# A change to a kernel

A Trainium2 kernel in Tile. Each change is traced through the code before it is run; then its result is given, and at the end why.

## The inputs

From the reference program:

~~~python
D_MODEL = 1024
BATCH = 1
SEQ = 256
DEPTH = 2
N_MEM = 256
RMS_EPS = 1e-6
MAX_POS_OFFSET = 1024
MASK_VALUE = -1e30
SSM_GROUPS = 32
SSM_GROUP_CH = 16
SSM_WIDTH = SSM_GROUPS * SSM_GROUP_CH
SSM_STATE = 64
MLA_HEADS = 8
MLA_Q_RANK = 512
MLA_KV_RANK = 256
MLA_NOPE = 64
MLA_ROPE = 32
MLA_V = 64
MLA_WIDTH = MLA_HEADS * MLA_V
ROPE_THETA = 10000.0
Q_BLOCK = 128
HG_HEADS = 4
HG_DK = 128
HG_DV = 128
HG_WIDTH = HG_HEADS * HG_DK
HG_CHUNK = 64
X_HEADS = 4
X_HEAD_DIM = 128
X_WIDTH = X_HEADS * X_HEAD_DIM
D_FF = -(-(8 * D_MODEL) // (3 * 256)) * 256
N_BRANCH = 3
IN_SPLITS = [SSM_WIDTH, MLA_Q_RANK, MLA_KV_RANK, MLA_ROPE,
             HG_HEADS * HG_DK, HG_HEADS * HG_DK, HG_HEADS * HG_DV, HG_HEADS * HG_DV,
             N_BRANCH * D_MODEL]
D_IN = sum(IN_SPLITS)
HEAD_DIM = 64
A_HEADS = 8
A_KV = 1
A_WINDOW = 128
A_QBLOCK = 128
B_HEADS = 8
B_KV = 2
CMP_LEN = 32
CMP_STRIDE = 16
CMP_HIDDEN = 256
SLC_LEN = 64
SLC_TOPN = 8
WIN_LEN = 512
B_QBLOCK = 128
C_HEADS = 16
def setup_inputs(seed=0):
    out = dict(first_inputs(seed))
    for name, value in second_inputs(seed + 1).items():
        if name != "x":
            out[name + "_2"] = value
    return out
def setup_inputs(seed=0):
    import zlib
    import numpy as np
    out = dict(_drawn_inputs(seed))
    spreads = {}
    factors = {'ssm_lam_re': 64.0,
     'ssm_lam_im': 3.712,
     'ssm_b_re': 5.275,
     'ssm_b_im': 5.169,
     'ssm_c_re': 5.256,
     'ssm_c_im': 5.194,
     'ssm_log_step': 3.943,
     'mla_q_norm': 8.0,
     'mla_kv_norm': 4.61,
     'norm_cross': 7.441,
     'norm_mem': 4.862,
     'b_ada_2': 8.0,
     'norm_g_2': 8.0,
     'a_sinks_2': 22.211,
     'cmp_pe_k_2': 8.0,
     'cmp_w1_k_2': 5.437,
     'cmp_w2_k_2': 5.116,
     'cmp_pe_v_2': 8.0,
     'final_g_2': 7.38}
    for name, (base, spread) in spreads.items():
        noise = np.random.default_rng([zlib.crc32(name.encode()), seed]).standard_normal(out[name].shape)
        drawn = base * np.exp(spread * noise) if base else spread * noise
        out[name] = __import__('jax').numpy.asarray(drawn.astype(out[name].dtype))
    for name, factor in factors.items():
        out[name] = (out[name] * factor).astype(out[name].dtype)
    return out
~~~

## The kernel

This version passes the check below. Parts that the changes do not touch are left out, as marked.

~~~python
import math
from contextlib import ExitStack
import numpy as np
import concourse.bass as bass
import concourse.tile as tile
from concourse import mybir
F32 = mybir.dt.float32
F32R = mybir.dt.float32r
BF16 = mybir.dt.bfloat16
I32 = mybir.dt.int32
AF = mybir.ActivationFunctionType
ALU = mybir.AluOpType
AX = mybir.AxisListType
PSUM = bass.MemoryType.PSUM
P = 128
NT = 2
D = 1024
EPS = 1e-6
NEG = -1e30
# ... lines 20 to 44 left out
    masks = np.concatenate([np.where(i[None, :] > i[:, None], NEG, 0.0), np.where(i[None, :] <= i[:, None], NEG, 0.0),
                            cm.reshape(P, -1)], 1).astype(np.float32)
# ... lines 47 to 81 left out
    tm = np.zeros((P, 9, P), np.float32)
# ... lines 83 to 109 left out
    main, _, tm, lm, masks = constants()
# ... lines 111 to 115 left out
        u, ql, kv, kr, hq, hf, hi, hg, gt = [w[:, edges[i]:edges[i + 1]] for i in range(9)]
# ... lines 117 to 139 left out
        br, bi = (a[n][l].transpose(1, 0, 2) for n in ("ssm_b_re", "ssm_b_im"))
# ... lines 141 to 154 left out
    qa, ka, va, za, qb, kc, vc, ks, vs, kw, vw, gb, zb = [e[:, sz[i]:sz[i + 1]] for i in range(13)]
# ... lines 156 to 173 left out
class Net:
    def __init__(self, ctx, tc, A, dbg=None):
        self.tc, self.nc, self.A, self.dbg = tc, tc.nc, A, dbg or {}
        self.cat = constants()[1]
        mk = lambda n, b, **k: ctx.enter_context(tc.tile_pool(name=n, bufs=b, **k))
# ... lines 179 to 185 stand in the diff
    def t(self, shape, tag, dtype=F32, bufs=1, pool=None):
        self.n += 1
        return (pool or self.wk).tile(list(shape), dtype, name=f"{tag}_{self.n}", tag=tag, bufs=bufs)
    def s(self, slot, shape, dtype=F32):
        w = {"E": 2048, "G": 1024, "M": 1024, "H": 512, "B": 512, "Q": 256}[slot[0]]
        n = int(np.prod(shape[1:]))
        assert n <= w, (slot, shape)
        t = self.t([P, w], slot, dtype)[:shape[0], :n]
        if len(shape) == 2:
            return t
        names = "abcd"[:len(shape) - 1]
        return t.rearrange(f"p ({' '.join(names)}) -> p {' '.join(names)}", **dict(zip(names, shape[1:])))
    def ps(self, pool, shape, tag):
        self.n += 1
        return pool.tile(list(shape), F32, name=f"{tag}_{self.n}", tag=tag)
    def accb(self, shape=(P, 512)):
        return self.ps(self.acc, shape, "acc")
    def trb(self, shape=(P, 512)):
# ... lines 204 to 209 stand in the diff
    def dump(self, name, ap):
        if name in self.dbg:
            self.nc.gpsimd.dma_start(self.dbg[name], ap)
    def bcast(self, name, n, tag, bufs=1):
# ... lines 214 to 217 left out
        nc, A = self.nc, self.A
# ... lines 219 to 227 left out
        nc, A = self.nc, self.A
# ... lines 229 to 232 left out
        b = self.cp.tile([P, 512], BF16, name="maskb")
        nc.vector.tensor_copy(b, mraw)
        self.maskb = {"causal": b[:, :P], "swa": b[:, P:2 * P], "cmp": b[:, 2 * P:]}
    def setup_hgrn(self):
        nc, A = self.nc, self.A
        self.tm = self.cp.tile([P, 9, P], F32R, name="tm")
        tm = self.tm.rearrange("p l q -> p (l q)")
# ... lines 240 to 249 left out
    def piece(self, src, cw, nk):
        nc = self.nc
        raw = self.t([P, 512], "raw", pool=self.rawp, bufs=None)[:, :nk * cw].rearrange("p (k c) -> p k c", k=nk)
        nc.sync.dma_start(raw, src)
        hi = self.t([P, 512], "whi", F32R, pool=self.hip, bufs=None)[:, :nk * cw].rearrange("p (k c) -> p k c", k=nk)
        nc.scalar.copy(hi, raw)
        lo = self.t([P, 512], "wlo", F32R, pool=self.lop, bufs=None)[:, :nk * cw].rearrange("p (k c) -> p k c", k=nk)
        nc.vector.tensor_sub(lo, raw, hi)
        return hi, lo
    def pieces(self, name, c, kt):
        W = self.A[name]
        cw = W.shape[3]
        return [(k, min(PK, kt - k), cw, W[c][:, k:k + min(PK, kt - k), :]) for k in range(0, kt, PK)]
    def mm3(self, ps, l, r, first, last):
        nc = self.nc
        nc.tensor.matmul(ps, l[0], r[0], start=first, stop=False)
        nc.tensor.matmul(ps, l[0], r[1], start=False, stop=False)
# ... lines 267 to 284 stand in the diff
        nc = self.nc
        w = parts[0].shape[1]
        r = self.t([P, w], tag, bufs=2)
        if len(parts) > 1:
            nc.gpsimd.tensor_add(r, parts[0], parts[1])
            src = r
        else:
            src = parts[0]
        nc.gpsimd.tensor_scalar(r, src, 1.0 / n, EPS, op0=ALU.mult, op1=ALU.add)
        r2 = self.t([P, w], tag + "b", bufs=2)
        nc.gpsimd.tensor_tensor(r2, r, self.nhalf[:, :w], op=ALU.pow)
        return r2
    def ssq(self, src, tag):
        n = src.shape[1]
        s = self.t([P, 1], tag, bufs=2)
        j = self.t([P, 512], "junk", BF16)
        self.nc.scalar.activation(j[:, :n], src, AF.Square, accum_out=s)
        return s
    def transT(self, src, kt, t, tag, scale=None, slots=None):
        if slots:
            hi, lo = self.s(slots[0], [P, kt, P], F32R), self.s(slots[1], [P, kt, P], F32R)
        else:
            hi, lo = self.t([P, kt, P], f"{tag}h{t}", F32R), self.t([P, kt, P], f"{tag}l{t}", F32R)
        self.transT_into(src, kt, hi, lo, 0, scale)
        return hi, lo
    def transT_into(self, src, kt, hi, lo, k_at, scale=None):
        nc = self.nc
        for b in range(0, kt, 4):
            nb = min(4, kt - b)
            pt = self.trb([P, 4, P])[:, :nb]
            for j in range(nb):
                nc.tensor.transpose(pt[:, j, :], src[:, (b + j) * P:(b + j + 1) * P], self.ident)
            h, l = hi[:, k_at + b:k_at + b + nb, :], lo[:, k_at + b:k_at + b + nb, :]
            if scale is None:
                nc.scalar.copy(h, pt)
                nc.vector.tensor_sub(l, pt, h.bitcast(F32))
            else:
                nc.scalar.mul(h, pt, scale)
                nc.vector.scalar_tensor_tensor(l, pt, scale, h.bitcast(F32), op0=ALU.mult, op1=ALU.subtract)
# ... lines 324 to 331 left out
    def sincos(self, ang, k, s, c, sign=1.0):
# ... lines 333 to 337 left out
        nc.vector.tensor_scalar(ang, ang, PI_IN, -PI_IN, op0=ALU.min, op1=ALU.max)
# ... lines 339 to 345 stand in the diff
        order = [h for b in range(step) for h in range(b, nh, step)]
        for h0 in range(0, nh, hp):
            hs = order[h0:h0 + hp]
# ... lines 349 to 374 left out
            pts = self.t([P, hp * nkt, P], "probT", bufs=2)
            self.copy(pts, pt)
# ... lines 377 to 382 stand in the diff
        nc = self.nc
# ... lines 384 to 391 left out
        S = {"knT": [], "kp": [], "qnT": [], "V": []}
# ... lines 393 to 410 left out
    def mla_qkv(self, l, S):
        nc = self.nc
        KT = self.s("E0", [96, 8, 256])
# ... lines 414 to 418 left out
                nc.vector.tensor_copy(kf[:, :, 64:], S["kp"][t].unsqueeze(1).to_broadcast([P, 4, 32]))
# ... lines 420 to 425 left out
        QT = [self.s(f"M{t}", [96, 8, P]) for t in range(NT)]
        for i in range(2):
            pqq = self.proj(S["qnT"], f"wuq{l}", i, 4)
            for t in range(NT):
                q = self.t([P, 512], "w2a", bufs=2)[:, :384].rearrange("p (h d) -> p h d", h=4)
                src = pqq[t].rearrange("p (h d) -> p h d", h=4)
                nc.scalar.copy(q[:, :, :64], src[:, :, :64])
                tmp = self.t([P, 2, 4, 16], "qpet")
                self.rope1(None, src[:, :, 64:80], src[:, :, 80:96],
                           self.mcos[:, t, :].unsqueeze(1).to_broadcast([P, 4, 16]),
                           self.msin[:, t, :].unsqueeze(1).to_broadcast([P, 4, 16]),
# ... lines 437 to 457 stand in the diff
        r = self.t([P, 8], "rden", bufs=2)[:, :n]
        nc.vector.reciprocal(r, den[:, :n])
        nc.vector.tensor_mul(y.rearrange("p (h d) -> p h d", h=n), o, self.bc(r, o.shape[2]))
    def headsT(self, src, out, w=P, slot=None):
        n = src.shape[1] // w
        tp = self.trb([P, 4, P])[:w, :n]
        for j in range(n):
            self.nc.tensor.transpose(tp[:, j, :], src[:, j * w:(j + 1) * w], self.ident)
        self.copy(out, tp)
    def hg_f(self, l, hT):
        nc = self.nc
        lb = self.lower() if l else None
        S = {"lfh": [], "lfl": [], "kT": [], "qT": [], "V": [], "G": []}
        ps = self.proj(hT, f"win{l}", 2, 8)
# ... lines 472 to 497 left out
        for t in range(NT):
            tp = self.trb([P, 4, P])
            for j in range(4):
                nc.tensor.transpose(tp[:, j, :], aa[t][:, j * P:(j + 1) * P], self.ident)
            kT = self.s(f"H{10 + t}", [P, 4, P])
            nc.scalar.copy(kT, tp)
            S["kT"].append(kT)
# ... lines 505 to 511 stand in the diff
            nc.vector.scalar_tensor_tensor(th, th, 1.0, ps[t], op0=ALU.add, op1=ALU.mult)
            tp = self.trb([P, 4, P])
            for j in range(4):
                nc.tensor.transpose(tp[:, j, :], th[:, j * P:(j + 1) * P], self.ident)
            qT = self.s(f"H{12 + t}", [P, 4, P])
            nc.scalar.mul(qT, tp, 0.5)
# ... lines 518 to 529 stand in the diff
            nc.vector.scalar_tensor_tensor(th, th, 1.0, ps[t], op0=ALU.add, op1=ALU.mult)
# ... lines 531 to 542 stand in the diff
                    for half in range(2):
                        d = self.atb([P, 512])
                        for i, (a, b) in enumerate(((0, 4),) if half == 0 else ((4, 7), (7 + t, 8 + t))):
                            T = self.tm[:, a:b, :].rearrange("p l t -> p (l t)")
# ... lines 547 to 587 left out
    def hg_out(self, S):
        nc = self.nc
        outT = []
        for t in range(NT):
            o = self.accb([P, 4, P])
            for h in range(4):
                A = S["A"][t, h // 2]
                nc.tensor.matmul(o[:, h, :], A[0][:, h % 2, :], S["V"][t][:, h * P:(h + 1) * P], start=True, stop=t == 0)
                if t == 1:
                    nc.tensor.matmul(o[:, h, :], A[1][:, h % 2, :], S["V"][0][:, h * P:(h + 1) * P], start=False, stop=True)
# ... lines 598 to 615 left out
        nc, A = self.nc, self.A
        sg = self.cst("sgn")
        raw = self.t([P, 3, 32], "s5raw")
# ... lines 619 to 621 left out
        st, a, ph, th, w1, w2, w3, w4, hs, cre, cim, rho = (f[:, i, :] for i in range(12))
# ... lines 623 to 635 left out
        nc.scalar.activation(w1, a, AF.Tanh, scale=0.5)
# ... lines 637 to 641 left out
        cb, sb = self.t([P, 32, 16], "s5cb"), self.t([P, 32, 16], "s5sb")
        nc.vector.tensor_mul(base, self.bc(th, 16), self.cst("cidx").unsqueeze(1).to_broadcast([P, 32, 16]))
        self.sincos(flat(ang), flat(k), flat(pi), flat(pr))
        self.sincos(flat(base), flat(kb), flat(sb), flat(cb), sign=sg)
        nc.scalar.activation(hs, ph, AF.Sin, scale=0.5)
# ... lines 647 to 676 left out
    def s5_build(self, l, q, T):
# ... lines 678 to 686 left out
        X, Y, CX, CY = (bcr[:, i] for i in range(4))
# ... lines 688 to 691 left out
# ... lines 692 to 712 stand in the diff
        tmp = self.s("B9", [P, 8, 4, 16])
        nc.vector.tensor_mul(cT, m4(CX), b4(T["pr"][:, gs, 4:8]))
        nc.vector.tensor_mul(tmp, m4(CY), b4(T["pi"][:, gs, 4:8]))
# ... lines 716 to 718 left out
        lo = lambda v: v[:, gs, 0:8].unsqueeze(2).to_broadcast([P, 8, 8, 8])
        hi = lambda v: v[:, gs, 8:16].unsqueeze(3).to_broadcast([P, 8, 8, 8])
        nc.vector.tensor_mul(cs, lo(T["cb"]), hi(T["cb"]))
        nc.vector.tensor_mul(tmp, lo(T["sb"]), hi(T["sb"]))
# ... lines 723 to 725 left out
        nc.vector.tensor_mul(tmp, lo(T["sb"]), hi(T["cb"]))
# ... lines 727 to 732 left out
    def s5_apply(self, q, W, u, gT):
        nc = self.nc
        uc = W["io"].rearrange("p t g h -> p t (g h)")
# ... lines 736 to 752 stand in the diff
        nc.vector.tensor_mul(V2, V, W["cs"])
# ... lines 754 to 760 stand in the diff
        w = self.s("B8", [P, 512])
        nc.vector.tensor_mul(w, sw, W["sn"])
        V2 = self.s("B9", [P, 512])
# ... lines 764 to 776 stand in the diff
# ... lines 777 to 780 left out
        nc.scalar.activation(a, a, AF.Tanh, scale=math.sqrt(2.0 / math.pi))
        nc.vector.scalar_tensor_tensor(a, a, 1.0, y, op0=ALU.add, op1=ALU.mult)
        self.dump(f"s5g{q}", a)
        for t in range(NT):
# ... lines 785 to 791 stand in the diff
            v = self.t([P, 512], f"s5u{t}")
            self.copy(v, ps[t])
            u.append(v)
        gT = []
# ... lines 796 to 806 stand in the diff
        self.xs = [self.cp.tile([P, D], F32, name=f"x{t}") for t in range(NT)]
# ... lines 808 to 819 left out
    def lower(self):
# ... lines 821 to 836 left out
# ... lines 837 to 843 stand in the diff
            self.nc.scalar.activation(g, ps[t], AF.Tanh, scale=0.5)
            out.append(g)
        return out
    def gains(self, l):
        nc, A = self.nc, self.A
# ... lines 849 to 853 left out
    def mixer(self, l):
        nc, A = self.nc, self.A
        g = self.bcast(f"norm_mix{l}", D, "gbc")
        hT = self.normT(self.xs, g)
# ... lines 858 to 883 stand in the diff
                nc.vector.scalar_tensor_tensor(y, gt[t], 1.0, ps[t], op0=ALU.add, op1=ALU.mult)
# ... lines 885 to 891 stand in the diff
                for t in range(NT):
                    a = self.s(f"Q{2 + t}", [P, 256])
                    nc.scalar.activation(a, ps[t][:, 256:], AF.Tanh, scale=0.5)
                    nc.vector.scalar_tensor_tensor(a, a, 1.0, ps[t][:, :256], op0=ALU.add, op1=ALU.mult)
                    nc.vector.scalar_tensor_tensor(a, gt[t][:, s * 256:(s + 1) * 256], 1.0, a, op0=ALU.add, op1=ALU.mult)
                    m = mg[t][:, j * 256:(j + 1) * 256]
                    nc.vector.scalar_tensor_tensor(m, a, 0.5, m, op0=ALU.mult, op1=ALU.add)
# ... lines 899 to 909 stand in the diff
                for c in range(2):
                    w = self.piece(W[c][:, k:k + 1, :], 512, 1)
# ... lines 912 to 921 left out
        for c in range(2):
            ps = self.proj(lhs, name, c, kt, tm=3 * c)
            for t in range(NT):
                x = self.xs[t][:, c * 512:(c + 1) * 512]
                if gate is None:
                    nc.vector.tensor_add(x, x, ps[t])
                else:
# ... lines 929 to 948 stand in the diff
            k = self.t([P, 512], "w2a", bufs=2)
# ... lines 950 to 967 stand in the diff
            q = self.t([P, 512], "w2a", bufs=2)
            self.copy(q, ps[t])
            qT = self.s(f"H{4 + t}", [P, 4, P])
            self.headsT(q, qT)
            o = self.accb([P, 4, P])
            den = self.t([P, 8], "den", bufs=2)
# ... lines 974 to 979 left out
    def ffn(self, l):
        nc = self.nc
        g = self.bcast(f"norm_ffn{l}", D, "gbc")
        hT = self.normT(self.xs, g)
        E = [self.s(f"E{t}", [P, 16, P], F32R) for t in range(NT)]
        Hs = [self.s(f"H{i}", [P, 4, P], F32R) for i in range(14)]
        def at(i, k, n):
            if k < 8:
                return E[i // 2][:, (i % 2) * 8 + k:(i % 2) * 8 + k + n, :]
# ... lines 989 to 1013 stand in the diff
            for t in range(NT):
                self.dump(f"xf{l}{t}", self.xs[t])
        g = self.bcast("normf", D, "gbc")
# ... lines 1017 to 1019 left out
    def ada_start(self, l):
        nc, A = self.nc, self.A
        c = self.t([P, 8], "adac")
        nc.gpsimd.dma_start(c, A["c"])
        th = self.t([P, 8], "adat")
        nc.scalar.activation(th, c, AF.Tanh, scale=0.5)
        nc.vector.scalar_tensor_tensor(th, th, 1.0, c, op0=ALU.add, op1=ALU.mult)
        nc.vector.tensor_scalar(th, th, 0.5, None, op0=ALU.mult)
# ... lines 1028 to 1049 stand in the diff
    def norm_ada(self, l):
        nc = self.nc
        g = self.bcast(f"normg{l}", D, "gbc")
        e = self.s("E1", [P, 2, D])
        shift, scale = self.ada_row(l, 0, e[:, 0, :]), self.ada_row(l, 1, e[:, 1, :])
        gate = self.ada_row(l, 2, self.s("G0", [P, D]))
        nc.vector.scalar_tensor_tensor(g, scale, 1.0, g, op0=ALU.add, op1=ALU.mult)
# ... lines 1057 to 1062 left out
    def rope2(self, ps, t, slot):
        nc = self.nc
        r = self.cst("rope").rearrange("p (t a f) -> p t a f", t=NT, a=4)[:, t]
        x = ps.rearrange("p (h a f) -> p h a f", a=2, f=32)
        out = self.s(slot, [P, 512])
        o = out.rearrange("p (h a f) -> p h a f", a=2, f=32)
        tmp = self.s("B7", [P, 8, 2, 32])
        nc.vector.tensor_mul(o, x, r[:, 0:2].unsqueeze(1).to_broadcast([P, 8, 2, 32]))
        nc.vector.tensor_mul(tmp[:, :, 0], x[:, :, 1], r[:, 2].unsqueeze(1).to_broadcast([P, 8, 32]))
        nc.vector.tensor_mul(tmp[:, :, 1], x[:, :, 0], r[:, 3].unsqueeze(1).to_broadcast([P, 8, 32]))
        nc.vector.tensor_add(o, o, tmp)
        return out
    def silu2(self, ps, slot):
        nc = self.nc
        z = self.s(slot, [P, 512])
        nc.scalar.activation(z, ps, AF.Tanh, scale=0.5)
        nc.vector.scalar_tensor_tensor(z, z, 1.0, ps, op0=ALU.add, op1=ALU.mult)
        return z
# ... lines 1081 to 1087 stand in the diff
        U2 = self.s("B4", [P, 2, 256])
# ... lines 1089 to 1101 left out
        for i in range(4):
            w = self.s(("B0", "B1", "B2", "B8")[i], [P, 2, 256])
            nc.gpsimd.dma_start(w, A[f"w1{n}"][:, 8 + 2 * i:10 + 2 * i, :])
            w1.append(w)
        wj = lambda j: big[:, j] if j < 8 else w1[(j - 8) // 2][:, j % 2]
# ... lines 1107 to 1113 stand in the diff
                                 start=j == 0, stop=j == 15)
        y = hp[:, :, :30]
# ... lines 1116 to 1118 left out
        nc.vector.tensor_mul(a, a, y)
# ... lines 1120 to 1126 stand in the diff
            r = self.t([P, 2, 15], "cmk")
            nc.vector.tensor_copy(r.rearrange("p g c -> p (g c)"), out[:, :30])
            return r
        for m in range(2):
# ... lines 1131 to 1137 stand in the diff
        return r
    def even(self):
        nc, A = self.nc, self.A
        sc = 0.125
        hT, gate = self.norm_ada(0)
        sinks = self.bcast("sinks", 8, "sinks")
        KT = self.s("E0", [P, 4, 256])
        keys, V, gl, Q = [], [], [], {}
        ps = self.proj(hT, "wev", 2, 8)
# ... lines 1147 to 1150 left out
        ps = self.proj(hT, "wevv", 0, 8)
        for t in range(NT):
            v = self.s(f"H{t}", [P, 448])
            self.copy(v, ps[t][:, :448])
            V.append(v)
            s = self.t([P, 3, 8], f"ngl{t}")
# ... lines 1157 to 1183 stand in the diff
            f = self.t([P, 3, 8], "nf", bufs=2)
            acc = Y[t][:, 1, :].rearrange("p (h d) -> p h d", h=8)
            for br in range(2):
                o = self.accb([P, 8, 64])
                self.softmax_av(8, lambda h: hs(Q[1, t], h),
# ... lines 1189 to 1195 stand in the diff
                    nc.vector.tensor_mul(acc, o, self.bc(f[:, 1 + br, :], 64))
                else:
                    y = self.t([P, 512], "w2a", bufs=2).rearrange("p (h d) -> p h d", h=8)
# ... lines 1199 to 1220 left out
            nc.vector.tensor_scalar(f[:, 0, :], f[:, 0, :], self.cst("valid")[:, t:t + 1], None, op0=ALU.mult)
            y = self.t([P, 512], "w2a", bufs=2).rearrange("p (h d) -> p h d", h=8)
# ... lines 1223 to 1237 stand in the diff
                nc.vector.tensor_mul(y, y, Z[c, t])
                self.transT_into(y, 4, oT[t][0], oT[t][1], 4 * c, scale=0.5)
        self.residual(oT, out, 8, gate=gate)
    def odd(self):
        nc = self.nc
        hT, gate = self.norm_ada(1)
# ... lines 1244 to 1271 stand in the diff
            self.dump(f"xe{t}", self.xs[t])
# ... lines 1273 to 1279 left out
def build(tc, A, out, dbg=None):
# ... lines 1281 to 1285 left out
def kernel(**inputs):
# ... lines 1287 to 1291 left out
    arrays, A = {}, {}
    for name, a in lay.items():
        arrays[f"in_{name}_dram"] = a
        A[name] = nc.dram_tensor(f"in_{name}_dram", a.shape, mybir.dt.from_np(a.dtype), kind="ExternalInput").ap()
# ... lines 1296 to 1300 left out
~~~

## The check

Each version is built for the chip and then run in the instruction-level simulator with its race detector on. The run must end, and the outputs must be finite and agree with the reference within bounds. A version can fail by a data race, a semaphore race, a deadlock, NaN or inf, wrong values, a read of memory that it has not written, or a refusal by the build. The simulator fills memory that was never written with NaN and refuses most reads of bytes that still belong to an earlier tile. Tile gives a tile its slot at its first write; tiles of one tag take their slots in the order in which the code first writes them, while other ready work may be reordered; a deadlock over slots is found when the kernel is built. The race detector takes semaphore waits and drains, with what follows from them, as order. Queue order serves between TensorE's matmuls and transposes, except in the row-tile case below; on another engine it does not order a compute instruction's write after an earlier compute instruction's read, whatever the distance. It also counts as data races, when nothing orders them, two engines on one PSUM bank and 32-partition quadrant, reads included; two matmuls from different row tiles of one tiling mode into one bank and quadrant; and two Pool instructions in which different Q7 cores both read or both write the same 16 partitions, the cores being counted from each operand's start partition. A wait on an engine's compute instruction covers its earlier compute instructions. Most reads of SBUF or PSUM bytes last written under another tensor's name are refused, padding included.

## Change 1, to the kernel above

~~~diff
--- before.py
+++ after.py
@@ -179,7 +179,8 @@
         self.cp = mk("const", 1)
         self.rawp, self.hip, self.lop = mk("raw", 5), mk("whi", 5), mk("wlo", 5)
         self.wk = mk("work", 1)
-        self.acc, self.psT, self.psA = mk("acc", 4, space=PSUM), mk("psT", 2, space=PSUM), mk("psA", 2, space=PSUM)
+        self.acc, self.psT, self.psA, self.psS = mk("acc", 3, space=PSUM), mk("psT", 2, space=PSUM), mk("psA", 2, space=PSUM), mk("psS", 1, space=PSUM)
+        self.fq = []
         self.drp = mk("spill", 1, space=bass.MemoryType.DRAM)
         self.n = 0
         self.evc = 0
@@ -204,6 +205,26 @@
         return self.ps(self.psT, shape, "tr")
     def atb(self, shape=(P, 512)):
         return self.ps(self.psA, shape, "at")
+    def sb(self, shape=(P, 512)):
+        return self.ps(self.psS, shape, "sb")
+    def later(self, gen):
+        self.fq.append(gen)
+    def fill(self, n):
+        while n > 0 and self.fq:
+            try:
+                next(self.fq[0])
+                n -= 1
+            except StopIteration:
+                self.fq.pop(0)
+    def drain(self):
+        while self.fq:
+            self.fill(1)
+    def run(self, gen):
+        try:
+            while True:
+                next(gen)
+        except StopIteration as e:
+            return e.value
     def cst(self, name):
         o, n = self.cat[name]
         return self.cst_t[:, o:o + n]
@@ -267,18 +288,27 @@
         nc.tensor.matmul(ps, l[1], r[0], start=False, stop=last)
     def kpair(self, lhs, k):
         return lhs(k) if callable(lhs) else (lhs[0][:, k, :], lhs[1][:, k, :])
-    def proj(self, lhs, name, c, kt, tm=0, nt=NT):
+    def proj_y(self, lhs, name, c, kt, tm=0, nt=NT, every=0):
         cw = self.A[name].shape[3]
         ps = [self.accb([P, cw]) for _ in range(nt)]
-        todo = []
+        held = []
         for k, _, cw, src in self.pieces(name, c, kt):
-            w = self.piece(src, cw, 1)
-            for t in range(nt):
-                todo.append((t if k >= kt - tm else -1, k, t, w))
-        todo.sort(key=lambda e: e[:3])
-        for _, k, t, (hi, lo) in todo:
-            self.mm3(ps[t], self.kpair(lhs[t], k), (hi[:, 0, :], lo[:, 0, :]), k == 0, k == kt - 1)
+            hi, lo = self.piece(src, cw, 1)
+            mm = lambda t, k=k, hi=hi, lo=lo: self.mm3(ps[t], self.kpair(lhs[t], k), (hi[:, 0, :], lo[:, 0, :]), k == 0, k == kt - 1)
+            if k >= kt - tm:
+                held.append(mm)
+            else:
+                for t in range(nt):
+                    mm(t)
+            if every and k % every == every - 1:
+                self.fill(1)
+            yield
+        for t in range(nt):
+            for mm in held:
+                mm(t)
         return ps
+    def proj(self, *a, **k):
+        return self.run(self.proj_y(*a, **k))
     def copy(self, out, in_):
         self.nc.scalar.copy(out, in_)
     def rstd(self, parts, n, tag):
@@ -339,7 +369,7 @@
         nc.scalar.activation(s, ang, AF.Sin, scale=sign)
         nc.scalar.activation(k, ang, AF.Abs)
         nc.scalar.activation(c, k, AF.Sin, scale=-1.0, bias=self.hpi)
-    def softmax_av(self, nh, qT, kT, nk, masks, v, scale, o, den, sink=None, step=1):
+    def softmax_av(self, nh, qT, kT, nk, masks, v, scale, o, den, sink=None, step=1, fill=0):
         nc = self.nc
         hp = min(nh, 512 // nk)
         nkt = nk // P
@@ -377,6 +407,7 @@
             for j, h in enumerate(hs):
                 for k in range(nkt):
                     nc.tensor.matmul(o[:, h, :], pts[:, j * nkt + k, :], v(h, k), start=k == 0, stop=k == nkt - 1)
+            self.fill(fill)
     def bc(self, ap, n):
         return ap.unsqueeze(2).to_broadcast([P, ap.shape[1], n])
     def rope1(self, pe, x1, x2, cs, sn, tmp, o1, o2):
@@ -437,21 +468,17 @@
                            (tmp[:, 0], tmp[:, 1]), q[:, :, 64:80], q[:, :, 80:96])
                 self.headsT(q.rearrange("p h d -> p (h d)"), QT[t][:, i * 4:i * 4 + 4, :], w=96)
         S["KT"], S["QT"] = KT, QT
-    def mla_attn(self, S):
-        nc = self.nc
-        outT = []
-        for t in range(NT):
-            nk = (t + 1) * P
-            o = self.accb([P, 8, 64])
-            den = self.t([P, 8], "den", bufs=2)
-            self.softmax_av(8, lambda h: S["QT"][t][:, h, :], lambda h: S["KT"][:, h, :nk], nk,
-                            [(t * P, self.maskb["causal"])], lambda h, k: S["V"][k][:, h * 64:(h + 1) * 64],
-                            1.0 / math.sqrt(96.0), o, den)
-            y = self.t([P, 512], "w2a", bufs=2)
-            self.divide(y, o, den)
-            self.dump(f"att_oT{t}", y)
-            outT.append(self.transT(y, 4, t, "oT"))
-        return outT
+    def mla_attn(self, S, t, fill=0):
+        nk = (t + 1) * P
+        o = self.accb([P, 8, 64])
+        den = self.t([P, 8], "den", bufs=2)
+        self.softmax_av(8, lambda h: S["QT"][t][:, h, :], lambda h: S["KT"][:, h, :nk], nk,
+                        [(t * P, self.maskb["causal"])], lambda h, k: S["V"][k][:, h * 64:(h + 1) * 64],
+                        1.0 / math.sqrt(96.0), o, den, fill=fill)
+        y = self.t([P, 512], "w2a", bufs=2)
+        self.divide(y, o, den)
+        self.dump(f"att_oT{t}", y)
+        return self.transT(y, 4, t, "oT")
     def divide(self, y, o, den):
         nc = self.nc
         n = o.shape[1]
@@ -505,7 +532,7 @@
         return S
     def hg_q(self, l, hT, S):
         nc = self.nc
-        ps = self.proj(hT, f"win{l}", 1, 8)
+        ps = yield from self.proj_y(hT, f"win{l}", 1, 8)
         for t in range(NT):
             th = self.t([P, 512], "w2a", bufs=2)
             nc.scalar.activation(th, ps[t], AF.Tanh, scale=0.5)
@@ -518,12 +545,12 @@
             S["qT"].append(qT)
     def hg_v(self, l, hT, S, gnh):
         nc = self.nc
-        ps = self.proj(hT, f"win{l}", 3, 8)
+        ps = yield from self.proj_y(hT, f"win{l}", 3, 8)
         for t in range(NT):
             v = self.s(f"H{t}", [P, 512])
             nc.scalar.copy(v, ps[t])
             S["V"].append(v)
-        ps = self.proj(hT, f"win{l}", 4, 8)
+        ps = yield from self.proj_y(hT, f"win{l}", 4, 8)
         for t in range(NT):
             th = self.s(f"H{2 + t}", [P, 512])
             nc.scalar.activation(th, ps[t], AF.Tanh, scale=0.5)
@@ -531,12 +558,13 @@
             th3 = th.rearrange("p (h d) -> p h d", h=4)
             nc.vector.tensor_mul(th3, th3, gnh.unsqueeze(1).to_broadcast([P, 4, P]))
             S["G"].append(th)
-    def hg_scores(self, S):
-        nc = self.nc
-        koff = self.s("H14", [P, 4, P])
-        S["A"] = {}
-        for t in range(NT):
-            for hp in range(2):
+    def hg_scores(self, S, t, hp):
+        nc = self.nc
+        if t + hp == 0:
+            S["koff"], S["A"] = self.s("H14", [P, 4, P]), {}
+        koff = S["koff"]
+        if True:
+            if True:
                 E = self.s(f"E{1 - hp}", [P, 2, 8, P])
                 for j in range(2):
                     h = hp * 2 + j
@@ -692,21 +720,21 @@
         nc.vector.tensor_mul(bT, m4(X), b4(T["Lr"][:, gs, :]))
         nc.vector.tensor_mul(tmp, m4(Y), b4(T["Li"][:, gs, :]))
         nc.vector.tensor_add(bT, bT, tmp)
-        kp = self.trb([64, 8, 16])
+        kp = self.sb([64, 8, 16])
         for g in range(8):
             nc.tensor.matmul(kp[:, g, :], bT[:, g].rearrange("p t h -> p (t h)"), CX[:, g, :], start=True, stop=True)
         K = self.t([64, 8, 16], "s5K")
         nc.vector.tensor_add(K, kp, dd)
         both = self.s("B2", [P, 4, 8, 16])
         tz = both[0:64]
-        tp = self.trb([64, 4, P])
+        tp = self.sb([64, 4, P])
         for i in range(4):
             nc.tensor.matmul(tp[:, i, :], self.cst("pt")[:64].rearrange("p (t m) -> p t m", t=4)[:, i, :],
                              K.rearrange("p g h -> p (g h)"), start=True, stop=True)
         self.copy(tz.rearrange("p t g h -> p t (g h)"), tp)
         bL = self.s("G0", [64, 8, P])
         for hf in range(2):
-            tp = self.trb([64, 4, P])
+            tp = self.sb([64, 4, P])
             for i in range(4):
                 nc.tensor.transpose(tp[:, i, :], bT[:, hf * 4 + i].rearrange("p t h -> p (t h)"), self.ident)
             self.copy(bL[:, hf * 4:hf * 4 + 4, :], tp)
@@ -736,17 +764,17 @@
         for t in range(NT):
             for r in range(4):
                 nc.scalar.dma_start(uc[t * 32:(t + 1) * 32, r, :], u[t][r:P:4, q * P:(q + 1) * P])
-        up = self.trb([64, 8, 64])
+        up = self.sb([64, 8, 64])
         for g in range(8):
             nc.tensor.transpose(up[:, g, :], uc.rearrange("c t n -> c (t n)")[:, g:512:8], self.ident[64:, 64:])
         U = self.s("B10", [64, 8, 64])
         self.copy(U, up)
-        vp = self.trb([P, 512])
+        vp = self.sb([P, 512])
         for g in range(8):
             nc.tensor.matmul(vp[:, g * 64:(g + 1) * 64], W["bL"][:, g, :], U[:, g, :], start=True, stop=True)
         V, w = self.s("B7", [P, 512]), self.s("B8", [P, 512])
         nc.scalar.copy(V, vp)
-        sw = self.trb([P, 512])
+        sw = self.sb([P, 512])
         nc.tensor.matmul(sw, self.cst("swap"), V, start=True, stop=True)
         nc.vector.tensor_mul(w, sw, W["sn"])
         V2 = self.s("B9", [P, 512])
@@ -754,7 +782,7 @@
         nc.vector.tensor_add(V2, V2, w)
         X = self.s("B7", [P, 512])
         nc.vector.tensor_tensor_scan(X, W["rho"], V2, 0.0, op0=ALU.mult, op1=ALU.add)
-        sw = self.trb([P, 512])
+        sw = self.sb([P, 512])
         nc.tensor.matmul(sw, self.cst("swap"), X, start=True, stop=True)
         R = self.t([P, 8, 65], "s5R")
         nc.gpsimd.memset(R[:, :, 0:1], 0.0)
@@ -764,13 +792,13 @@
         nc.vector.tensor_mul(V2, X, W["cs"])
         g3 = lambda v: v.rearrange("p (g c) -> p g c", g=8)
         nc.vector.tensor_sub(R[:, :, 1:65], g3(V2), g3(w))
-        yp = self.trb([64, 8, 64])
+        yp = self.sb([64, 8, 64])
         for g in range(8):
             nc.tensor.matmul(yp[:, g, :], U[:, g, :], W["tz"][:, :, g, :], start=True, stop=False)
             nc.tensor.matmul(yp[:, g, :], R[:, g, 0:64], W["cT"][:, g].rearrange("p t h -> p (t h)"), start=False, stop=True)
         yc = W["io"]
         self.copy(yc, yp.rearrange("c g (t h) -> c t g h", t=4))
-        tp = self.trb([P, 64, 4])
+        tp = self.sb([P, 64, 4])
         for t in range(4):
             nc.tensor.transpose(tp[:, :, t], yc[:, t].rearrange("c g h -> c (g h)"), self.ident[64:, 64:])
         y = tp.rearrange("p c t -> p (c t)")
@@ -785,7 +813,7 @@
             s, hi, lo = a[:, t * P:(t + 1) * P], gT[t][0][:, q, :], gT[t][1][:, q, :]
             nc.scalar.mul(hi, s, 0.5)
             nc.vector.scalar_tensor_tensor(lo, s, 0.5, hi.bitcast(F32), op0=ALU.mult, op1=ALU.subtract)
-    def s5(self, l, hT, T, W):
+    def s5_in(self, l, hT):
         ps = self.proj(hT, f"win{l}", 5, 8)
         u = []
         for t in range(NT):
@@ -796,11 +824,7 @@
         for t in range(NT):
             g = self.t([P, 8, P], ("xn", "gbc")[t], F32R)
             gT.append((g[:, 0:4, :], g[:, 4:8, :]))
-        for q in range(4):
-            self.s5_apply(q, W, u, gT)
-            if q < 3:
-                W = self.s5_build(l, q + 1, T)
-        return gT
+        return u, gT
     def prepare(self):
         nc, A = self.nc, self.A
         self.setup()
@@ -837,7 +861,7 @@
         nc.vector.tensor_scalar(e[3], e[2], -1.0, 1.0, op0=ALU.mult, op1=ALU.add)
         return e[2], e[3]
     def gate(self, l, hT, i, c):
-        ps = self.proj(hT, f"win{l}", 6 + 2 * i + c, 8)
+        ps = yield from self.proj_y(hT, f"win{l}", 6 + 2 * i + c, 8)
         out = []
         for t in range(NT):
             g = self.t([P, 512], f"gate{t}")
@@ -858,26 +882,42 @@
         gq, gkv, gn = self.gains(l)
         T = self.s5_tables(l)
         W = self.s5_build(l, 0, T)
-        gT = self.s5(l, hT, T, W)
+        u, gT = self.s5_in(l, hT)
         M = self.mla_lat(l, hT, gq, gkv)
         if l == 0:
             self.setup_masks()
             self.setup_hgrn()
         H = self.hg_f(l, hT)
+        self.s5_apply(0, W, u, gT)
         self.mla_qkv(l, M)
-        oM = self.mla_attn(M)
-        self.hg_q(l, hT, H)
-        self.hg_scores(H)
-        self.hg_v(l, hT, H, gn)
-        mg = [self.s(f"M{t}", [P, D]) for t in range(NT)]
+        W = self.s5_build(l, 1, T)
+        mg = []
+        def first():
+            mg.extend(self.s(f"M{t}", [P, D]) for t in range(NT))
+            for c in range(2):
+                gt = yield from self.gate(l, hT, 1, c)
+                ps = yield from self.proj_y(oM, f"wmo{l}", c, 4)
+                for t in range(NT):
+                    nc.vector.scalar_tensor_tensor(mg[t][:, c * 512:(c + 1) * 512], gt[t], 1.0, ps[t], op0=ALU.add, op1=ALU.mult)
+        self.later(self.hg_q(l, hT, H))
+        oM = [self.mla_attn(M, 0, fill=3)]
+        self.s5_apply(1, W, u, gT)
+        self.later(self.hg_v(l, hT, H, gn))
+        oM.append(self.mla_attn(M, 1, fill=3))
+        W = self.s5_build(l, 2, T)
+        self.drain()
+        self.later(first())
+        for i in range(4):
+            self.hg_scores(H, i // 2, i % 2)
+            self.fill(6)
+            if i == 1:
+                self.s5_apply(2, W, u, gT)
+                W = self.s5_build(l, 3, T)
+        self.s5_apply(3, W, u, gT)
+        oH = self.hg_out(H)
+        self.drain()
         for c in range(2):
-            gt = self.gate(l, hT, 1, c)
-            ps = self.proj(oM, f"wmo{l}", c, 4)
-            for t in range(NT):
-                nc.vector.scalar_tensor_tensor(mg[t][:, c * 512:(c + 1) * 512], gt[t], 1.0, ps[t], op0=ALU.add, op1=ALU.mult)
-        oH = self.hg_out(H)
-        for c in range(2):
-            gt = self.gate(l, hT, 2, c)
+            gt = self.run(self.gate(l, hT, 2, c))
             ps = self.proj(oH, f"who{l}", c, 4)
             for t in range(NT):
                 y = gt[t]
@@ -885,7 +925,7 @@
                 m = mg[t][:, c * 512:(c + 1) * 512]
                 nc.vector.tensor_add(m, m, y)
         for c in range(2):
-            gt = self.gate(l, hT, 0, c)
+            gt = self.run(self.gate(l, hT, 0, c))
             for s in range(2):
                 j = 2 * c + s
                 ps = self.proj(gT, f"wglu{l}", j, 4, tm=3 if j == 3 else 0)
@@ -899,11 +939,13 @@
         for t in range(NT):
             self.dump(f"mg{l}{t}", mg[t])
         mT = [self.transT(mg[t], 8, t, "hT", scale=0.5) for t in range(NT)]
+        eT = self.mem_norm(l)
         self.residual(mT, f"wout{l}", 8)
+        return eT
     def residual(self, lhs, name, kt, gate=None, kmajor=False):
         nc = self.nc
         if kmajor:
-            ps = [[self.accb() for _ in range(NT)] for _ in range(2)]
+            ps = [[self.accb(), self.accb()], [self.accb(), self.sb()]]
             W = self.A[name]
             todo = []
             for k in range(kt):
@@ -929,20 +971,23 @@
                     y = self.t([P, 512], "w2a", bufs=2)
                     nc.vector.tensor_mul(y, ps[t], gate[:, c * 512:(c + 1) * 512])
                     nc.vector.tensor_add(x, x, y)
-    def mem_kv(self, l):
+    def mem_norm(self, l):
         nc, A = self.nc, self.A
         g = self.s("G0", [P, D])
         nc.gpsimd.dma_start(g, A[f"norm_mem{l}"].partition_broadcast(P).rearrange("p o n -> p (o n)"))
         mT = []
         for t in range(NT):
-            m = self.s(f"M{t}", [P, D])
-            nc.gpsimd.dma_start(m, A["mem"][t * P:(t + 1) * P, :])
-            s = [self.ssq(m[:, c * 512:(c + 1) * 512], f"ssq{c}") for c in range(2)]
-            r = self.rstd(s, D, "rs")
-            nc.vector.scalar_tensor_tensor(m, m, r, g, op0=ALU.mult, op1=ALU.mult)
+            m = [self.s(f"B{4 * t + c + 4}", [P, 512]) for c in range(2)]
+            for c in range(2):
+                nc.gpsimd.dma_start(m[c], A["mem"][t * P:(t + 1) * P, c * 512:(c + 1) * 512])
+            r = self.rstd([self.ssq(m[c], f"ssq{c}") for c in range(2)], D, "rs")
             e = self.s(f"E{t}", [P, 16, P], F32R)
-            self.transT_into(m, 8, e[:, 0:8, :], e[:, 8:16, :], 0)
+            for c in range(2):
+                nc.vector.scalar_tensor_tensor(m[c], m[c], r, g[:, c * 512:(c + 1) * 512], op0=ALU.mult, op1=ALU.mult)
+                self.transT_into(m[c], 4, e[:, 0:8, :], e[:, 8:16, :], 4 * c)
             mT.append((e[:, 0:8, :], e[:, 8:16, :]))
+        return mT
+    def mem_k(self, l, mT):
         KT = [self.s(f"H{i}", [P, 2, 256]) for i in range(2)]
         ps = self.proj(mT, f"wxkv{l}", 0, 8)
         for t in range(NT):
@@ -950,18 +995,21 @@
             self.copy(k, ps[t])
             for i in range(2):
                 self.headsT(k[:, i * 256:(i + 1) * 256], KT[i][:, :, t * P:(t + 1) * P])
+        return KT
+    def mem_v(self, l, mT):
         V = []
         ps = self.proj(mT, f"wxkv{l}", 1, 8)
         for t in range(NT):
             v = self.s(f"H{2 + t}", [P, 512])
             self.copy(v, ps[t])
             V.append(v)
-        return KT, V
-    def cross(self, l):
+        return V
+    def cross(self, l, mT):
         nc = self.nc
         g = self.bcast(f"norm_cross{l}", D, "gbc")
+        V = self.mem_v(l, mT)
         hT = self.normT(self.xs, g)
-        KT, V = self.mem_kv(l)
+        KT = self.mem_k(l, mT)
         ps = self.proj(hT, f"wxq{l}", 0, 8, tm=3)
         oT = []
         for t in range(NT):
@@ -989,25 +1037,24 @@
             if k < 20:
                 return Hs[3 * i + (k - 8) // 4][:, (k - 8) % 4:(k - 8) % 4 + n, :]
             return Hs[12 + i // 2][:, (i % 2) * 2 + k - 20:(i % 2) * 2 + k - 20 + n, :]
-        cvec, d = self.ada_start(l)
+        self.later(self.ada(l))
         for c in range(11):
-            ps = self.proj(hT, f"wgu{l}", c, 8)
+            ps = self.proj(hT, f"wgu{l}", c, 8, every=2)
             for t in range(NT):
                 a = self.s(f"Q{2 * (c % 2) + t}", [P, 256])
                 nc.scalar.activation(a, ps[t][:, :256], AF.Tanh, scale=0.5)
                 nc.vector.scalar_tensor_tensor(a, a, 1.0, ps[t][:, :256], op0=ALU.add, op1=ALU.mult)
                 nc.vector.scalar_tensor_tensor(a, a, 0.5, ps[t][:, 256:], op0=ALU.mult, op1=ALU.mult)
                 self.transT_into(a, 2, at(2 * t, 2 * c, 2), at(2 * t + 1, 2 * c, 2), 0)
-            if 1 <= c < 7:
-                self.ada(l, c - 1, cvec, d)
         H = [lambda k, t=t: (at(2 * t, k, 1)[:, 0, :], at(2 * t + 1, k, 1)[:, 0, :]) for t in range(NT)]
+        self.drain()
         self.residual(H, f"wdn{l}", 22, kmajor=True)
     def block1(self):
         for l in range(2):
-            self.mixer(l)
+            eT = self.mixer(l)
             for t in range(NT):
                 self.dump(f"xm{l}{t}", self.xs[t])
-            self.cross(l)
+            self.cross(l, eT)
             for t in range(NT):
                 self.dump(f"xc{l}{t}", self.xs[t])
             self.ffn(l)
@@ -1028,22 +1075,27 @@
         d = self.drp.tile([1, 3 * D], F32, name=f"adad{l}", tag=f"adad{l}")
         self.adad.append(d)
         return th, d
-    def ada(self, l, j, cvec, d):
+    def ada(self, l):
         nc, A = self.nc, self.A
-        acc = self.s("H14", [P, 512])
-        for k in range(8):
-            raw = self.t([P, 512], "raw", pool=self.rawp, bufs=None)
-            nc.sync.dma_start(raw, A[f"wada{l}"][j][:, k, :])
-            if k == 0:
-                nc.vector.tensor_scalar(acc, raw, cvec[:, 0:1], None, op0=ALU.mult)
-            else:
-                nc.vector.scalar_tensor_tensor(acc, raw, cvec[:, k:k + 1], acc, op0=ALU.mult, op1=ALU.add)
-        ps = self.atb([1, 512])
-        nc.tensor.matmul(ps, self.cst("ones"), acc, start=True, stop=True)
-        b = self.t([P, 512], "w2a", bufs=2)[0:1, :]
-        nc.gpsimd.dma_start(b, A[f"bada{l}"][:, j * 512:(j + 1) * 512])
-        nc.vector.tensor_add(b, b, ps)
-        nc.gpsimd.dma_start(d[:, j * 512:(j + 1) * 512], b)
+        cvec, d = self.ada_start(l)
+        for j in range(6):
+            acc = self.s("H14", [P, 512])
+            for k in range(8):
+                raw = self.t([P, 512], "raw", pool=self.rawp, bufs=None)
+                nc.sync.dma_start(raw, A[f"wada{l}"][j][:, k, :])
+                if k == 0:
+                    nc.vector.tensor_scalar(acc, raw, cvec[:, 0:1], None, op0=ALU.mult)
+                else:
+                    nc.vector.scalar_tensor_tensor(acc, raw, cvec[:, k:k + 1], acc, op0=ALU.mult, op1=ALU.add)
+                if k < 7:
+                    yield
+            ps = self.atb([1, 512])
+            nc.tensor.matmul(ps, self.cst("ones"), acc, start=True, stop=True)
+            b = self.t([P, 512], "w2a", bufs=2)[0:1, :]
+            nc.gpsimd.dma_start(b, A[f"bada{l}"][:, j * 512:(j + 1) * 512])
+            nc.vector.tensor_add(b, b, ps)
+            nc.gpsimd.dma_start(d[:, j * 512:(j + 1) * 512], b)
+            yield
     def ada_row(self, l, i, r):
         self.nc.gpsimd.dma_start(r, self.adad[l][:, i * D:(i + 1) * D].partition_broadcast(P).rearrange("p o n -> p (o n)"))
         return r
@@ -1081,7 +1133,7 @@
     def compress(self, n, src):
         nc, A = self.nc, self.A
         full = self.s("Q0", [P, 256])
-        tp = self.trb([P, NT, P])
+        tp = self.sb([P, NT, P])
         for t in range(NT):
             nc.tensor.transpose(tp[:, t, :], src[t], self.ident)
         self.copy(full, tp.rearrange("p t q -> p (t q)"))
@@ -1107,7 +1159,7 @@
         nw = A[f"w2{n}"].shape[2]
         w2 = self.s("Q1", [P, 2, P])[:, :, :nw]
         nc.gpsimd.dma_start(w2, A[f"w2{n}"])
-        hp = self.trb([P, 2, 32])
+        hp = self.sb([P, 2, 32])
         for m in range(2):
             for j in range(16):
                 nc.tensor.matmul(hp[:, m, :30], wj(j)[:, m * P:(m + 1) * P], U[:, j].rearrange("p g c -> p (g c)"),
@@ -1120,7 +1172,7 @@
         nc.scalar.activation(a, a, AF.Tanh, scale=math.sqrt(2.0 / math.pi))
         nc.vector.scalar_tensor_tensor(a, a, 1.0, y, op0=ALU.add, op1=ALU.mult)
         nc.vector.tensor_scalar(a, a, 0.5, None, op0=ALU.mult)
-        out = self.trb([P, P])
+        out = self.sb([P, P])
         if n == "k":
             for m in range(2):
                 nc.tensor.matmul(out[:, :30], w2[:, m, :], a[:, m, :], start=m == 0, stop=m == 1)
@@ -1131,7 +1183,7 @@
             nc.tensor.matmul(out[:30, :64], a[:, m, :], w2[:, m, :], start=m == 0, stop=m == 1)
         v = self.t([30, 64], "cmv")
         nc.vector.tensor_copy(v, out[:30, :64])
-        sp = self.trb([P, 64])
+        sp = self.sb([P, 64])
         nc.tensor.matmul(sp, self.cst("sel")[:30, :], v, start=True, stop=True)
         r = self.s("B6", [P, 8, 64])
         nc.vector.tensor_mul(r, sp.unsqueeze(1).to_broadcast([P, 8, 64]), self.bc(self.cst("blk"), 64))
@@ -1157,27 +1209,30 @@
             nc.scalar.activation(s, ps[t][:, 448:472].rearrange("p (b h) -> p b h", b=3), AF.Tanh, scale=0.5)
             nc.vector.tensor_scalar(s, s, 1.0, 0.5, op0=ALU.add, op1=ALU.mult)
             gl.append(s)
-        kc = self.compress("k", [k[:, 128:256] for k in keys])
-        vc = self.compress("v", [v[:, 64:192] for v in V])
         def queries(c):
-            ps = self.proj(hT, "wev", c, 8)
+            ps = yield from self.proj_y(hT, "wev", c, 8)
             for t in range(NT):
                 q = self.rope2(ps[t], t, f"H{12 + t}")
                 Q[c, t] = self.s(f"H{2 + 2 * c + t}", [P, 4, P])
                 self.headsT(q, Q[c, t])
         hs = lambda T, h: T[(h % 2) * 64:(h % 2) * 64 + 64, h // 2, :]
         Y = [self.s(f"M{t}", [P, 2, 512]) for t in range(NT)]
-        queries(0)
+        self.run(queries(0))
+        Z = {}
+        self.later(queries(1))
         for t in range(NT):
             nk = (t + 1) * P
             o = self.accb([P, 8, 64])
             den = self.t([P, 8], "den", bufs=2)
             masks = [(t * P, self.maskb["causal"])] + ([(0, self.maskb["swa"])] if t else [])
             self.softmax_av(8, lambda h: hs(Q[0, t], h), lambda h: KT[(h % 2) * 64:(h % 2) * 64 + 64, 0, :nk], nk, masks,
-                            lambda h, k: V[k][:, 0:64], sc, o, den, sink=sinks, step=2)
+                            lambda h, k: V[k][:, 0:64], sc, o, den, sink=sinks, step=2, fill=2)
             self.divide(Y[t][:, 0, :], o, den)
             self.dump(f"oa{t}", Y[t][:, 0, :])
-        queries(1)
+        self.drain()
+        kc = self.compress("k", [k[:, 128:256] for k in keys])
+        vc = self.compress("v", [v[:, 64:192] for v in V])
+        self.later(self.gates_z(hT, "wev", 3, Z, 6))
         for t in range(NT):
             nk = (t + 1) * P
             den = self.t([P, 3, 8], "den3", bufs=2)
@@ -1189,7 +1244,7 @@
                                 lambda h: KT[(h % 2) * 64:(h % 2) * 64 + 64, 2 + br, :nk], nk,
                                 [(t * P, self.maskb["causal"])],
                                 lambda h, k: V[k][:, 192 + br * 128 + (h % 2) * 64:192 + br * 128 + (h % 2) * 64 + 64],
-                                sc, o, den[:, 1 + br, :], step=2)
+                                sc, o, den[:, 1 + br, :], step=2, fill=1)
                 nc.vector.reciprocal(f[:, 1 + br, :], den[:, 1 + br, :])
                 nc.vector.tensor_mul(f[:, 1 + br, :], f[:, 1 + br, :], gl[t][:, 1 + br, :])
                 if br == 0:
@@ -1223,15 +1278,16 @@
             nc.vector.tensor_mul(y, oc, self.bc(f[:, 0, :], 64))
             nc.vector.tensor_add(acc, acc, y)
             self.dump(f"ob{t}", Y[t][:, 1, :])
-        self.gated(hT, "wev", 3, Y, 6, "weo", gate)
-    def gated(self, hT, name, c0, Y, h0, out, gate):
+        self.drain()
+        self.gated(Z, Y, "weo", gate)
+    def gates_z(self, hT, name, c0, Z, h0):
+        for c in range(2):
+            ps = yield from self.proj_y(hT, name, c0 + c, 8)
+            for t in range(NT):
+                Z[c, t] = self.silu2(ps[t], f"H{h0 + 2 * c + t}")
+    def gated(self, Z, Y, out, gate):
         nc = self.nc
         oT = [(self.t([P, 8, P], f"hTh{t}", F32R), self.t([P, 8, P], f"hTl{t}", F32R)) for t in range(NT)]
-        Z = {}
-        for c in range(2):
-            ps = self.proj(hT, name, c0 + c, 8)
-            for t in range(NT):
-                Z[c, t] = self.silu2(ps[t], f"H{h0 + 2 * c + t}")
         for c in range(2):
             for t in range(NT):
                 y = Y[t][:, c, :]
@@ -1244,28 +1300,32 @@
         KT = self.s("E0", [P, 8, 256])
         Y = [self.s(f"M{t}", [P, 2, 512]) for t in range(NT)]
         hs = lambda T, h: T[(h % 2) * 64:(h % 2) * 64 + 64, h // 2, :]
+        QT, V, Z = {}, {}, {}
+        def qkv(c):
+            ps = yield from self.proj_y(hT, "wod", 2 + c, 8)
+            for t in range(NT):
+                self.headsT(self.rope2(ps[t], t, f"H{12 + t}"), KT[:, 4 * c:4 * c + 4, t * P:(t + 1) * P])
+            ps = yield from self.proj_y(hT, "wod", c, 8)
+            for t in range(NT):
+                QT[c, t] = self.s(f"H{4 + 2 * c + t}", [P, 4, P])
+                self.headsT(self.rope2(ps[t], t, f"H{12 + t}"), QT[c, t])
+            ps = yield from self.proj_y(hT, "wod", 4 + c, 8)
+            for t in range(NT):
+                V[c, t] = self.s(f"H{2 * c + t}", [P, 512])
+                self.copy(V[c, t], ps[t])
+        self.run(qkv(0))
         for c in range(2):
-            QT, V = {}, {}
-            ps = self.proj(hT, "wod", 2 + c, 8)
-            for t in range(NT):
-                self.headsT(self.rope2(ps[t], t, f"H{12 + t}"), KT[:, 4 * c:4 * c + 4, t * P:(t + 1) * P])
-            ps = self.proj(hT, "wod", c, 8)
-            for t in range(NT):
-                QT[t] = self.s(f"H{4 + 2 * c + t}", [P, 4, P])
-                self.headsT(self.rope2(ps[t], t, f"H{12 + t}"), QT[t])
-            ps = self.proj(hT, "wod", 4 + c, 8)
-            for t in range(NT):
-                V[t] = self.s(f"H{2 * c + t}", [P, 512])
-                self.copy(V[t], ps[t])
+            self.later(qkv(1) if c == 0 else self.gates_z(hT, "wod", 6, Z, 8))
             for t in range(NT):
                 nk = (t + 1) * P
                 o = self.accb([P, 8, 64])
                 den = self.t([P, 8], "den", bufs=2)
-                self.softmax_av(8, lambda h: hs(QT[t], h), lambda h: hs(KT[:, 4 * c:4 * c + 4], h)[:, :nk], nk,
+                self.softmax_av(8, lambda h: hs(QT[c, t], h), lambda h: hs(KT[:, 4 * c:4 * c + 4], h)[:, :nk], nk,
                                 [(t * P, self.maskb["causal"])],
-                                lambda h, k: V[k][:, h * 64:(h + 1) * 64], 0.125, o, den, step=2)
+                                lambda h, k: V[c, k][:, h * 64:(h + 1) * 64], 0.125, o, den, step=2, fill=3)
                 self.divide(Y[t][:, c, :], o, den)
-        self.gated(hT, "wod", 6, Y, 8, "woo", gate)
+            self.drain()
+        self.gated(Z, Y, "woo", gate)
     def block2(self, out):
         self.even()
         for t in range(NT):
~~~

### Trace

1. The diff, in order.
- Pools: `acc` goes 4 to 3 banks and `psS` is new with 1. `fq`, `sb`, `later`, `fill`, `drain` and `run` are new.
- `proj` becomes generator `proj_y`, with `every` and `held`.
- `softmax_av` gains `fill`; `mla_attn` does one t per call.
- `hg_q`, `hg_v` and `gate` become generators; `hg_scores` does one (t, hp) per call, with H14 kept in `S["koff"]`.
- `s5_build`, `s5_apply` and `compress` move from tag "tr" to "sb". `s5` is split and its quarters are spread over the mixer.
- `residual` kmajor uses three `accb` and one `sb`.
- `mem_kv` is split into `mem_norm` (B4, B5, B8, B9, G0, E0, E1), `mem_k` and `mem_v`.
- `ada` becomes a generator over H14, raw, "at" and w2a.
- `even` and `odd` queue queries, qkv and `gates_z`; `compress` moves behind the first attention.

2. PSUM total. 3 + 2 + 2 + 1 = 8 tiles of at most 2 KiB. The Trainium skill's PSUM page gives 8 banks per partition, so the pools fit exactly.

3. Does `proj_y` keep the accumulation order? Old sort key: every k below kt - tm first, by (k, t), then t-major. New: `mm(t)` for both t at once, held ones afterwards per t. For kt = 8, tm = 3: k = 0..4 interleaved, then t = 0 with k = 5, 6, 7, then t = 1. This is identical. The lambda binds k, hi and lo as defaults. `start` stays on k = 0 alone and the last term on k = 7. Three held pieces fit in five whi and wlo slots. `piece(src, cw, 1)` receives one k, so there is one yield per k.

4. Can a generator be re-entered? `every` is passed only by `ffn`, whose `proj` is run directly; the queue then holds `ada`, which calls no `fill`. The queued `hg_q`, `hg_v`, `first`, `queries`, `qkv` and `gates_z` use `proj_y` with every = 0. No generator calls `next` on itself.

5. Do three `acc` slots suffice in the mixer?
- `mla_attn(M, 0)`: nk = 128, hp = 4, two groups. o is first written in group 0. `fill(3)` then opens `hg_q` with two slots, making three live. Six of eight yields are used.
- `divide` frees o, and `mla_attn(M, 1)` takes the third slot again.
- With nk = 256, hp = 2 there are four groups and 12 steps. Steps 1 and 2 finish the k loop of `hg_q`; the next call evicts both ps before `hg_v` writes its own. Every slot wait is on an eviction traced earlier, so no cycle forms.

6. Which slots does the queued work write during MLA attention? `hg_v` gets steps 3 to 12. Its eight first-projection yields are steps 3 to 10, and its V copies to H0 and H1 occur on step 11, inside the fill behind group 3. All MLA score and AV matmuls are traced by then, wherever MLA V lies. `hg_q` writes H12 and H13 after group 1's fill begins; K is in E0 and Q in M0, M1. The slot of MLA V stands on left-out lines.

7. `first` and `hg_out`. `first` yields 8 + 4 + 8 + 4 = 24 times, and four `fill(6)` take exactly 24. At the last yield the k = 3 matmuls of c = 1 are already traced, so every read of oM precedes `hg_out`, even if that reuses the "oT" tags. Suspended, `first` holds two acc slots and its gate tiles; `hg_out` takes the third for o at t = 0 and again at t = 1. The shown part has one o per t. `mg` takes M0 and M1 after QT's last read, because `first` is queued after `mla_attn(M, 1)`.

8. S5 spread. W lives in B slots and G0 across other phases. `s5_apply(0)` precedes `s5_build(1)`, and likewise to quarter 3, so each W is consumed before its tags are rewritten. gT occupies "xn" and "gbc"; no `bcast` to "gbc" or `normT` falls between `s5_in` and the GLU in printed lines. Slots used in `mla_lat`, `hg_f` and the `hg_scores` middle are left out; a clash with B or G0 there can be neither shown nor excluded.

9. One "sb" slot: does any tile overlap the next? `up` is copied to U before `vp`; `vp` to V before `sw`; `sw` is read by `tensor_mul` before the next. `yp` is copied before `tp`, and `y`, a view of `tp`, is last read by the final gelu multiply before the next build. In `s5_build`, `kp` is read into K before `tp`. In `compress`, `hp` is last read before `out`, and `out` is copied to v before `sp`. No two are needed together. `up` reads rows 64 up and `vp` rows 0 to 63 in the same bank; between them stands the copy of `up`, on which both the slot release and U depend. The row-tile warning on the PSUM page is met by that semaphore order.

10. kmajor residual. `self.drain()` has emptied the queue; three acc and one sb are free once ffn's last ps is evicted. Four tiles in four banks, each with its own accumulation group.

11. `ada`. 6 × 8 = 48 yields; `ffn` fills at k = 1, 3, 5, 7 for 11 c, giving 44, and `drain` does the rest. `Hs` ends at H13, so H14 is free. b goes to DRAM row d before `norm_ada` reads it, both being traced through tile d. cvec stays live and the next `ada_start` comes after the drain. The first trip writes acc with `tensor_scalar`, so nothing is read unwritten.

12. `mem_norm`. Each m half is [P, 512] in B, its DMA covers it, and `transT_into` with kt = 4 writes columns 4c..4c+3 of both halves of E. t = 0 gives B4, B5; t = 1 gives B8, B9. eT stays in E0, E1 through `residual`, `mem_v`, `normT` and `mem_k`; printed lines allocate no E until `ffn`. V is in H2, H3, KT in H0, H1, q in H4 up: disjoint.

13. `odd`. `qkv(1)` writes KT columns 4..7, H2, H3, H6, H7, with H12, H13, B7 as scratch, while attention 0 reads KT 0..3, H0, H1, H4, H5. It has 24 yields; 6 groups × 3 = 18 are filled and `drain` does the rest before c = 1 reads. `gates_z` writes H8..H11, disjoint again. acc stays at 2 + 1.

14. `even`. `queries(1)` writes H4, H5 beside reads of H2, H3. `compress` now comes after both queries; V is in H0, H1 and untouched. The slot of `keys` is left out: if it were H12, H13 the moved read would matter. `gates_z` writes H6 and H7 during the branch loop, and H8 and H9 in the `drain` after it: 4 steps at t = 0 and 8 at t = 1, so Z[0] arrives at the ninth. The compressed branch's own accumulators are left out; one fits beside the two held.

15. Weighing. Counts of banks, yields and slot lives all close on printed lines. The riskiest new access is `hg_out` before `first` is drained, closed by 4 × `fill(6)` = 24 yields. What remains is doubt about left-out slot names for `keys`, MLA V and the latents. The forecast is that the run ends with the right values.

Verdict before the run: it passes the check (chance of passing: 73 in 100).

### Result

The version passed the check.

## Why change 1 passed

A near version deadlocked:

~~~text
DeadlockException: Deadlock detected!
Tile s5R_2086_7832 (needed by I-7833, InstMemset from kernel.py::788) is waiting for a slot of tag 's5R' of pool 'work' (bufs=1); all of that tag's slots are held by s5R_1947_7291.
Tile B6_2036_7634 (needed by I-7640, InstTensorTensor from kernel.py::753) is waiting for a slot of tag 'B6' of pool 'work' (bufs=1); all of that tag's slots are held by B6_1776_6696.
Tile B5_2035_7633 (needed by I-7636, InstTensorTensor from kernel.py::749) is waiting for a slot of tag 'B5' of pool 'work' (bufs=1); all of that tag's slots are held by B5_1775_6695.
[cut]
~~~

From that version to this one:

~~~diff
--- before.py
+++ after.py
@@ -946,5 +946,5 @@
         nc = self.nc
         if kmajor:
-            ps = [[self.accb() for _ in range(NT)] for _ in range(2)]
+            ps = [[self.accb(), self.accb()], [self.accb(), self.sb()]]
             W = self.A[name]
             todo = []
~~~

The tightest place is `residual` with `kmajor=True`. It interleaves: `for k in range(kt)`, then `for c in range(2)`, over two token tiles, so four sums stay open until the last of 22 k steps. The pool is `mk("acc", 3, space=PSUM)`. `[[self.accb(), self.accb()], [self.accb(), self.sb()]]` draws the fourth from `psS`. All four can open because there are three acc slots and one sb slot, and the last `ps` of `ffn` gets evicted.

The near version differs only there, asking `accb` for all four. Its fourth tile needs an "acc" slot, freed only when an earlier sum has finished and been read. Those sums need all 22 k steps. Each c = 1 piece stays held for the fourth tile's matmul, and `whi` and `wlo` have five slots each, so the pieces run out first. That closes a circle. The left-out end of the kmajor loop is not needed for this.

The printed message names `s5R`, `B6` and `B5`, not "acc". Likely these are later mixer tiles backed up behind the stuck residual: the `s5R` memset needs no data, so one tile takes the slot early and the next waits. The acc pair would be in the cut part. The slot rule comes from the check's text and the message. Tile found this at build, so no program reached a chip.

The trace in hindsight. The forecast was right. Step 10 decided it, with step 2's eight banks: three acc and one sb give the four kmajor tiles a bank each. It did not say that all four must be open at once, nor that five piece slots close the circle.

Step 6 is false in "H12 and H13 after group 1's fill begins". Counting groups from 0, as that step does, steps 1 and 2 end the yields of `hg_q`, and step 3, still in group 0's fill for t = 1, writes H12 and H13.

Step 15 ranked `hg_out` as riskiest; its 24 yields recount correctly, but the near version broke at the residual.

Steps 6, 8 and 14 rested partly on left-out slots (MLA V, latents, `keys`). The pass settles these doubts for the simulator only.

To carry over. When a change takes a bank from a PSUM pool, count for each interleaved loop the accumulators open at once against the pool's `bufs`, and trace a slot message back past the tags it prints to the tile that cannot start.
